# A change to a kernel

A Trainium2 kernel in raw Bass. Each change is traced through the code before it is run; then its result is given, and at the end why.

## The inputs

From the reference program:

~~~python
D_MODEL = 1024
BATCH = 1
SEQ = 512
DEPTH = 1
DEC_BATCH = 1
DEC_SEQ = 256
PAST_LEN = 128
SSM_EXPAND = 2
D_INNER = SSM_EXPAND * D_MODEL
SSM_HEAD_DIM = 64
SSM_HEADS = D_INNER // SSM_HEAD_DIM
SSM_GROUPS = 8
HEADS_PER_GROUP = SSM_HEADS // SSM_GROUPS
D_STATE = 128
CONV_K = 5
CHUNK = 128
CONV_CH = D_INNER + 2 * SSM_GROUPS * D_STATE
DT_MIN = 1e-3
DT_MAX = 1e-1
POOL_WIDTH = D_MODEL
POOL_WINDOWS = (2, 4, 8, 16)
POOL_GROUPS = len(POOL_WINDOWS)
POOL_GROUP_DIM = POOL_WIDTH // POOL_GROUPS
N_EXPERTS = 16
CAPACITY_FACTOR = 2
EXPERT_FF = 2816
EPS = 1e-6
IN_COLS = D_INNER + CONV_CH + 2 * SSM_HEADS + POOL_WIDTH + 2 * D_MODEL
kernel_name = "hybrid_ssd_pool_ec_encoder"
~~~

The reference program's inputs, by name, type and shape:

~~~text
x_prompt: float32 [1, 512, 1024]
x_sample: float32 [1, 256, 1024]
norm_mix_w: float32 [1, 1024]
w_in: float32 [1, 1024, 9280]
conv_w: float32 [1, 5, 4096]
conv_b: float32 [1, 4096]
dt_bias_f: float32 [1, 32]
dt_bias_b: float32 [1, 32]
a_log_f: float32 [1, 32]
a_log_b: float32 [1, 32]
d_skip: float32 [1, 32]
ssm_norm_w: float32 [1, 2048]
w_ssm_out: float32 [1, 2048, 1024]
w_pool: float32 [1, 4, 256, 256]
pool_scale: float32 [1, 1024]
w_o: float32 [1, 1024, 1024]
norm_ffn_w: float32 [1, 1024]
w_router: float32 [1, 1024, 16]
w_gate: float32 [1, 16, 1024, 2816]
w_up: float32 [1, 16, 1024, 2816]
w_down: float32 [1, 16, 2816, 1024]
norm_final_w: float32 [1024]
~~~

## The kernel

This version passes the check below. Parts that the changes do not touch are left out, as marked.

~~~python
from contextlib import ExitStack
import concourse.bass as bass
from concourse import mybir
# ... lines 4 to 9 stand in the diff
P = 128
D = 1024
KD = D // P
SEQS = (512, 256)
T = sum(SEQS)
NT = T // P
NTP = SEQS[0] // P
# ... lines 17 to 22 left out
CONV_IN = 2 + SEQS[0] + 4 + SEQS[1] + 2
CONV_OUT = CONV_IN - (TAPS - 1)
# ... lines 25 to 27 left out
POOL_AT = (PB, PB + SEQS[0] + PB)
POOL_IN = PB + SEQS[0] + PB + SEQS[1] + PB
# ... lines 30 to 34 left out
E = 16
CAPS = tuple(2 * s // E for s in SEQS)
SLOTS = sum(CAPS)
ROWS = 32 + E
FT = 2816 // P
UNITS = (2,) * 11
NU = len(UNITS)
RAW = 3
# ... lines 43 to 45 left out
UW = UT * P * (2 * KD + KD)
# ... lines 47 to 49 left out
DEC = 3
STATE_STEPS = ((0, 3), (1, 2), (2, 1), (4, 5))
STATE_FROM = (None, 0, 1, None)
# ... lines 53 to 62 left out
class Steps:
    def __init__(self, eng, sem, base=0):
        self.eng, self.sem, self.base, self.n = eng, sem, base, 0
    def __call__(self, ins):
        ins.then_inc(self.sem, 1)
        self.n += 1
        self.eng.wait_ge(self.sem, self.base + self.n)
class Alloc:
    def __init__(self, nc, ctx, held=None, cleared=()):
        self.nc, self.ctx, self.held, self.cleared = nc, ctx, held or ctx, list(cleared)
    def sb(self, name, shape, dt=F32):
        return self.ctx.enter_context(self.nc.sbuf_tensor(name, shape, dt))
    def ps(self, name, shape):
        return self.ctx.enter_context(self.nc.psum_tensor(name, shape, F32))
    def sem(self, name):
        return self.cleared.pop() if self.cleared else self.held.enter_context(self.nc.semaphore(name))
    def sems(self, *names):
        return [self.sem(n) for n in names]
def load_unit(sp, A, raw, s_raw, e, u):
    w = UNITS[u] * P * 3 * KD
    at = sum(UNITS[:u]) * P * 3 * KD * P
    slot = (NU * e + u) % RAW
    src = A["w_e"][e:e + 1, at:at + w * P].rearrange("e (p n) -> p (e n)", p=P)
    sp.dma_start(raw[:, slot, 0:w], src).then_inc(s_raw[slot], 16)
def mixer(nc, block, signals, A, cst, acs, ys, us, gx, h2, xa, prob, idx, held, e_raw, s_eraw):
    with ExitStack() as ctx:
        a = Alloc(nc, ctx, signals)
        ident, tri_f, tri_b, ones, neg_half = cst
        h_hi, h_lo, edge, pscale, nw, fo, raw, wx_hi, wx_lo = held
# ... lines 92 to 128 left out
        with ExitStack() as proj:
            up_a = Alloc(nc, proj)
            gt = up_a.sb("g_tab", [P, 2, 3, T])
            y_hi, y_lo = [None] * G, [None] * G
            y_hi[G - 1], y_lo[G - 1], y_hi[G - 2] = (up_a.sb(n, [P, 2, T], F32R) for n in ("y_hi7", "y_lo7", "y_hi6"))
            pool_room = up_a.sb("pool_room", [P, 1216])
            y_lo[G - 2] = up_a.sb("y_lo6", [P, 2, T], F32R)
            for g in range(G - 2):
                y_hi[g], y_lo[g] = (up_a.sb(f"{n}{g}", [P, 2, T], F32R) for n in ("y_hi", "y_lo"))
        rows_t = a.sb("rows", [P, KD * T])
        hhT = a.sb("hhT", [P, 2, KD, P])
        sq = a.sb("sq2", [P, D])
        wo_raw4 = a.sb("wo_raw4", [P, 1, D])
# ... lines 142 to 144 left out
        a.sb("rest", [P, (4864 - 4 * D - 4 * KD * E - 32 * 5) // 4])
        wo_hi_t, wo_lo_t = (a.sb(n, [P, KD - 2, D], F32R) for n in ("wo_hi", "wo_lo"))
# ... lines 147 to 159 stand in the diff
                        for w, t in ((wx_hi, wo_hi_t), (wx_lo, wo_lo_t)))
        xin, x2, hh = (rows_t[:, i * 2 * D:(i + 1) * 2 * D].rearrange("p (s n) -> p s n", s=2) for i in range(3))
# ... lines 162 to 168 left out
        pooled = [room[:, (2 + i) * 2 * POOL_IN:(2 + i) * 2 * POOL_IN + 2 * T].rearrange("p (s n) -> p s n", s=2)
# ... lines 170 to 178 left out
        p_bc = off_banks[:, 0:T]
# ... lines 180 to 191 left out
        p_s = pdg_bank
        m_par, s_ysp, s_wh, s_wl = a.sems("m_par", "s_ysp", "s_wh", "s_wl")
        s_raw = a.sems("s_raw0", "s_raw1")
        m_up = a.sems("m_up0", "m_up1")
        s_yld = a.sems(*[f"s_yld{g}" for g in range(G - 1)])
        s_gt = a.sems("s_gt0", "s_gt1")
        s_yh, s_yl, s_yl7, s_ga, s_gb, s_mg, s_mh, s_ml = a.sems(
            "s_yh", "s_yl", "s_yl7", "s_ga", "s_gb", "s_mg", "s_mh", "s_ml")
        s_bc = a.sems(*[f"s_bc{i}" for i in range(DEC)])
        s_zero, s_go, s_cpar, s_fe, s_head = a.sems("s_zero", "s_go", "s_cpar", "s_fe", "s_head")
        m_fo = a.sems("m_fo0", "m_fo1")
        s_upz, s_win, s_edge, s_pool, s_ph, s_pl = a.sems(
            "s_upz", "s_win", "s_edge", "s_pool", "s_ph", "s_pl")
        s_proj, s_pad, s_tap0, s_tap, s_conv, s_tanh, s_u = a.sems("s_proj", "s_pad", "s_tap0", "s_tap", "s_conv", "s_tanh", "s_u")
        s_zt, s_zs = a.sems("s_zt", "s_zs")
        s_tr, s_xb, s_cbm, s_ct, s_xw = a.sems("s_tr", "s_xb", "s_cbm", "s_ct", "s_xw")
        s_ust, s_stm, s_st = a.sems("s_ust", "s_stm", "s_st")
        s_rel, s_seg, s_exp, s_wf, s_wb, s_m, s_y = a.sems("s_rel", "s_seg", "s_exp", "s_wf", "s_wb", "s_m", "s_y")
        s_ycs, s_yc, s_yz = a.sems("s_ycs", "s_yc", "s_yz")
# ... lines 211 to 217 stand in the diff
        m_x = a.sems(*[f"m_x{c}" for c in range(NT)])
        m_small, m_const, m_acs = a.sems("m_small", "m_const", "m_acs")
        m_xT = a.sems(*[f"m_xT{k}" for k in range(KD)])
        s_ssq, s_rstd, s_rows, s_hT = a.sems("s_ssq", "s_rstd", "s_rows", "s_hT")
        s_dt, s_dve, s_act, s_cum, s_cumT, s_copy = a.sems("s_dt", "s_dve", "s_act", "s_cum", "s_cumT", "s_copy")
        s_hh, s_hl = a.sems("s_hh", "s_hl")
        s_neg, s_absv, s_ones, s_dA, s_de = a.sems("s_neg", "s_absv", "s_ones", "s_dA", "s_de")
        prepared = (*m_x, *m_xT, m_small, s_ssq, s_rstd, s_rows, s_hT, s_dt, s_dve, s_act, s_cum, s_cumT, s_copy,
# ... lines 226 to 283 left out
        def width(n):
            return 4 * P if ssm_weight(0) > n >= 8 * G - 2 and not isinstance(LAST[n - (8 * G - 2)], int) else KD * P
# ... lines 286 to 291 stand in the diff
                sp.dma_start(x_rows[:, c], A["x"][c]).then_inc(m_x[c], 16)
            for k in range(KD):
                if 1 <= k <= 2:
                    sp.dma_start(raw[:, k - 1], A["w_x"][0, k - 1]).then_inc(s_raw[k - 1], 16)
# ... lines 296 to 302 left out
            def load(n, src):
                if n >= 2:
                    sp.wait_ge(s_wl, n - 1)
                sp.dma_start(raw[:, n % 2, 0:width(n)], src).then_inc(s_raw[n % 2], 16)
# ... lines 307 to 332 left out
            sp.dma_start(wr[:], A["w_router"]).then_inc(m_c, 16)
            sp.dma_start(nffn_c[:], A["norm_ffn_c"]).then_inc(m_c, 16)
            sp.wait_ge(s_proj, summed(2 * KD - 1))
            for k in range(5, KD):
                sp.dma_start(wo_raw[k], A["w_o"][k]).then_inc(s_wo[k], 16)
            sp.wait_ge(s_ml, KD)
# ... lines 339 to 346 stand in the diff
                    sp.dma_start(xin[:, t % 2, :], A["x"][t + 2]).then_inc(s_x[t % 2], 16)
                if t == NT - 1:
                    sp.wait_ge(s_o, NT)
                    load_unit(sp, A, e_raw, s_eraw, 0, 0)
# ... lines 351 to 359 stand in the diff
                if not (is0(gs) and c < DEC):
                    pool.wait_ge(s_y, 6 * gs + (c - DEC + 1))
# ... lines 362 to 366 left out
            def ssd(gs):
# ... lines 368 to 371 left out
                for lo, hi in ((0, NTP), (NTP, NT)):
                    col = chunk_col(lo)
                    ins = pool.tensor_copy(ct[:, lo:hi, :].rearrange("p c n -> p (c n)"),
                                           u[:, 3, col:col + (hi - lo) * P])
                ins.then_inc(s_ct, 1)
# ... lines 377 to 410 left out
            def load_up(n):
# ... lines 412 to 414 left out
                for lo, hi, at in ((0, SEQS[0], POOL_AT[0]), (SEQS[0], T, POOL_AT[1])):
                    pool.dma_start(up[n % 2][:, :, at:at + hi - lo],
                                   us[2 * q:2 * q + 2, :, lo:hi].rearrange("i p t -> p i t")).then_inc(m_up[n % 2], 16)
# ... lines 418 to 464 left out
            pool.wait_ge(m_c, 32)
            pool.sem_inc(s_go, 1)
            pool.tensor_tensor(wr[:], wr[:], nffn_c[:].unsqueeze(2).to_broadcast([P, KD, E]), ALU.mult).then_inc(s_wrn, 1)
            pool.wait_ge(s_proj, summed(2 * KD - 1))
# ... lines 469 to 477 stand in the diff
                rs = Steps(pool, s_rs2, 2 * t)
                rs(pool.tensor_scalar(ssq_r[:, t:t + 1], ssq_r[:, t:t + 1], 1.0 / D, EPS, ALU.mult, ALU.add))
                rs(pool.tensor_tensor(rstd_r[:, t:t + 1], ssq_r[:, t:t + 1], neg_half[:, 0:1], ALU.pow))
        @block.scalar
        def _(act):
            def high(n):
                act.wait_ge(s_raw[n % 2], 16 * (n // 2 + 1))
                if before(n):
                    act.wait_ge(s_proj, before(n))
                act.activation(unit(n, 0), raw[:, n % 2, 0:width(n)], ACT.Copy).then_inc(s_wh, 1)
            def fill_out(k):
# ... lines 489 to 491 left out
                if k < 8:
                    act.activation(out_buf[out_slot(n)], pp[k % 2][:, 0:T], ACT.Copy).then_inc(s_fe, 1)
                else:
                    act.activation(out_buf[out_slot(n)], pp[n % 2][:, 0:T], ACT.Tanh, scale=0.5).then_inc(s_fe, 1)
# ... lines 496 to 541 left out
            def tanh_z(g, j):
                lo, hi = (0, NTP) if j == 4 else (NTP, NT)
                act.wait_ge(s_proj, projected(g, j))
                if not is0(g):
                    act.wait_ge(s_yz, 6 * g + (hi - NT))
# ... lines 547 to 556 left out
            def span(gs, c):
                act.wait_ge(s_bc[c % DEC], 16 * NT // DEC * gs + 16 * (c // DEC + 1))
                act.wait_ge(s_head, 1)
                for h in range(H):
                    ins = act.activation(dec[:, c % DEC, 0, h, :], dec[:, c % DEC, 0, h, :], ACT.Relu,
                                         scale=-1.0, bias=head_tab[:, gs, ACUM, c, h:h + 1])
                ins.then_inc(s_rel, 1)
# ... lines 564 to 566 left out
            def square(gs, c):
# ... lines 568 to 572 left out
                act.activation(sqj[:], y[:, c, :], ACT.Square, accum_out=ssq[:, c:c + 1]).then_inc(s_sq, 1)
# ... lines 574 to 589 left out
            def y_high_turned(c):
                g = G - 1
                act.wait_ge(s_yt, 6 * g + (c + 1))
                for i in range(2):
                    ins = act.activation(y_hi[g][:, i, c * P:(c + 1) * P], pyt7[c % 2][:, i * P:(i + 1) * P], ACT.Copy,
                                         scale=nw[:, 2 * g + i:2 * g + i + 1])
                ins.then_inc(s_yte, 1)
# ... lines 597 to 769 left out
            def wo_high(k):
                act.wait_ge(s_wo[k], 16)
                act.activation(wo_hi[k], wo_raw[k], ACT.Copy).then_inc(s_woh, 1)
            def row_square(t):
# ... lines 774 to 776 left out
                act.activation(sq[:], x2[:, t % 2, :], ACT.Square, accum_out=ssq_r[:, t:t + 1]).then_inc(s_sq2, 1)
# ... lines 778 to 782 left out
            def softmax_exp(t):
                act.wait_ge(s_nb, 1 if t < NTP else 2)
                act.activation(prob[:, t, :], p_l[:, t * E:(t + 1) * E], ACT.Exp, bias=mxl[:, t:t + 1],
                               scale=rstd_r[:, t:t + 1], accum_out=den[:, t:t + 1]).then_inc(s_e, 1)
            def sums_out(lo, hi):
                for d, sign in enumerate((1.0, -1.0)):
                    rows_d = slice(d * G * H, (d + 1) * G * H)
                    ins = act.activation(acT[rows_d, lo:hi].rearrange("r c l -> r (c l)"), p_T[rows_d, 0:(hi - lo) * P],
                                         ACT.Copy, scale=sign)
                ins.then_inc(s_copy, 1)
            act.dma_start(ident[:], A["ident"]).then_inc(m_const, 16)
# ... lines 794 to 798 left out
            for c in range(NT):
                act.wait_ge(m_x[c], 16)
                act.activation(x_rows[:, c, :], x_rows[:, c, :], ACT.Square, accum_out=ssq_x[:, c:c + 1]).then_inc(s_ssq, 1)
# ... lines 802 to 863 left out
        def _(pe):
# ... lines 865 to 903 left out
            def gate_rows(g, c):
                j, part = (4, c) if c < NTP else (5, c - NTP)
# ... lines 906 to 1069 left out
            def rows_out(t, k0, k1):
                if k0 == 0:
                    pe.wait_ge(*((s_ga, KD - 1 + t) if t < 2 else (s_x2, t - 1)))
                for k in range(k0, k1):
                    pe.wait_ge(s_ml, k + 1)
                    pe.wait_ge(*((s_wl, ssm_weight(2 * KD + k) + 1) if k < 2 else (s_wol, k - 1)))
# ... lines 1076 to 1089 left out
            def logits(t):
                pe.wait_ge(s_wrn, 1)
# ... lines 1092 to 1096 left out
            def residual():
# ... lines 1098 to 1119 left out
                pe.wait_ge(s_pr, 1)
                for b in range(NTP):
                    mm = pe.transpose(p_s[0:E, b * P:(b + 1) * P], prob[:, b, :], ident[:])
# ... lines 1123 to 1125 left out
                route(4)
                rows_out(5, 2, 4)
                logits(4)
# ... lines 1129 to 1141 stand in the diff
            keep_warm(8, pp[0][:, 0:P])
            pe.wait_ge(s_ones, 1)
            pe.wait_ge(s_rstd, 2)
            for c in range(NT):
                mm = pe.matmul(p_bc[:, c * P:(c + 1) * P], rstd_x[:, c:c + 1].to_broadcast([P, P]), ident[:],
# ... lines 1147 to 1150 left out
            for k in range(KD):
                pe.wait_ge(s_hl, k + 1)
                for j in range(2):
                    for n0, n1 in ((0, SEQS[0]), (SEQS[0], T)):
# ... lines 1155 to 1194 left out
        def _(dve):
# ... lines 1196 to 1200 left out
            def pool_sum(n, s):
# ... lines 1202 to 1210 left out
                src, dst = win[(s - 1) % 2] if s else up[n % 2], win[s % 2]
                sums(dve.tensor_tensor(dst[:, :, 0:length], src[:, :, 0:length], src[:, :, shift:shift + length],
                                       ALU.add))
            def pool_in(n):
# ... lines 1215 to 1217 left out
                src, src_in = win[q % 2], up[n % 2]
                dve.wait_ge(s_win, sum(x + 1 for x in POOL_ORDER[:n + 1]))
                for at, length in zip(POOL_AT, SEQS):
                    left = src[:, :, at - half:at]
                    ins = dve.tensor_tensor(left, left, edge[:, q, 0:half].unsqueeze(1).to_broadcast([P, 2, half]),
                                            ALU.mult)
                    if half > 1:
                        right = src[:, :, at + length - 2 * half + 1:at + length - half]
                        ins = dve.tensor_tensor(right, right,
                                                edge[:, q, half:w - 1].unsqueeze(1).to_broadcast([P, 2, half - 1]),
                                                ALU.mult)
                ins.then_inc(s_edge, 1)
                dve.wait_ge(s_edge, n + 1)
                for at, lo, length in zip(POOL_AT, (0, SEQS[0]), SEQS):
                    ins = dve.scalar_tensor_tensor(out=pooled[1 - q % 2][:, :, lo:lo + length],
                                                   in0=src[:, :, at - half:at - half + length], scalar=1.0 / w,
                                                   in1=src_in[:, :, at:at + length], op0=ALU.mult, op1=ALU.subtract)
                ins.then_inc(s_pool, 1)
# ... lines 1236 to 1239 left out
            def conv(g, j, k0=1, k1=TAPS):
                w0 = j * (TAPS + 1)
                for k in range(k0, k1):
# ... lines 1243 to 1246 left out
                    ins = dve.scalar_tensor_tensor(out=u[:, j, :], in0=pad[:, j % 2, k:k + CONV_OUT],
                                                   scalar=conv_tab[:, g, w0 + k:w0 + k + 1], in1=u[:, j, :],
                                                   op0=ALU.mult, op1=ALU.add)
                    ins.then_inc(s_tap if k < TAPS - 1 else s_conv, 1)
# ... lines 1251 to 1255 left out
            def gate(g, j):
                lo, hi = (0, NTP) if j == 4 else (NTP, NT)
# ... lines 1258 to 1267 left out
            def y_low_turned(c):
                g = G - 1
                dve.wait_ge(s_yte, 6 * g + (c + 1))
                for i in range(2):
                    ins = dve.scalar_tensor_tensor(out=y_lo[g][:, i, c * P:(c + 1) * P], in0=pyt7[c % 2][:, i * P:(i + 1) * P],
# ... lines 1273 to 1275 left out
                ins.then_inc(s_yl7, 1)
# ... lines 1277 to 1304 left out
            def weighted(gs, c):
                dve.wait_ge(s_wf, 6 * gs + (c + 1))
                for h in range(H):
                    ins = dve.scalar_tensor_tensor(out=mat[:, c, h, :], in0=cbm[:, c, 1, :],
                                                   scalar=head_tab[:, gs, DT, c, H + h:H + h + 1], in1=mat[:, c, h, :],
                                                   op0=ALU.mult, op1=ALU.add)
                ins.then_inc(s_wb, 1)
            def spans(gs, c):
                dve.wait_ge(s_rel, 6 * gs + (c + 1))
                for h in range(H):
                    ins = dve.scalar_tensor_tensor(out=dec[:, c % DEC, 0, h, :], in0=dec[:, c % DEC, 1, h, :],
                                                   scalar=head_tab[:, gs, ACUM, c, H + h:H + h + 1],
                                                   in1=dec[:, c % DEC, 0, h, :], op0=ALU.add, op1=ALU.max)
                ins.then_inc(s_seg, 1)
# ... lines 1319 to 1322 left out
            def carry(gs, k):
# ... lines 1324 to 1330 left out
                for d, c in enumerate(STATE_STEPS[k]):
                    ins = dve.tensor_tensor(heads(stt[:, d, :]), heads(st[:, STATE_FROM[k], d, :]),
                                            per_head(head_tab[:, gs, DC, c, d * H:(d + 1) * H]), ALU.mult)
                ins.then_inc(s_stm, 1)
# ... lines 1335 to 1337 left out
            def combine(gs, c, ycs):
# ... lines 1339 to 1341 left out
                for d in dirs:
                    ins = dve.tensor_tensor(heads(off[:, d, :]), heads(poff[:, d, :]),
                                            per_head(head_tab[:, gs, DS, c, d * H:(d + 1) * H]), ALU.mult)
                ins.then_inc(s_ycs, 1)
# ... lines 1346 to 1354 left out
            def normed(gs):
                dve.wait_ge(s_rs, 2 * gs + 2)
                dve.wait_ge(s_yz, 6 * gs + NT)
                for c in range(NT):
                    ins = dve.tensor_scalar(y[:, c, :], y[:, c, :], rstd[:, c:c + 1], None, ALU.mult)
                ins.then_inc(s_yn, 1)
# ... lines 1361 to 1515 left out
            def wo_low(k):
                dve.wait_ge(s_woh, k - 1)
                dve.tensor_tensor(wo_lo[k], wo_raw[k], wo_hi[k].bitcast(F32), ALU.subtract).then_inc(s_wol, 1)
            def add(t):
                dve.wait_ge(s_x[t % 2], 16 * (t // 2 + 1))
                dve.wait_ge(s_o, t + 1)
                if t >= 2:
                    dve.wait_ge(s_xa[t % 2], 16 * (t // 2))
# ... lines 1524 to 1526 left out
                dve.tensor_tensor(x2[:, t % 2, :], p_o[t % 2][:], xin[:, t % 2, :], ALU.add).then_inc(s_x2, 1)
            def norm(t):
# ... lines 1529 to 1535 stand in the diff
                                         in1=nffn[:], op0=ALU.mult, op1=ALU.mult).then_inc(s_h, 1)
            def softmax(part, between=None):
                lo, hi = (0, NTP) if part == 0 else (NTP, NT)
                dve.wait_ge(s_l, hi)
                dve.wait_ge(s_rs2, 2 * hi)
                dve.tensor_reduce(mxl[:, lo:hi], p_l[:, lo * E:hi * E].rearrange("p (t e) -> p t e", t=hi - lo),
                                  AX_X, ALU.max, negate=True).then_inc(s_mx, 1)
                dve.wait_ge(s_mx, part + 1)
                dve.tensor_tensor(mxl[:, lo:hi], mxl[:, lo:hi], rstd_r[:, lo:hi], ALU.mult).then_inc(s_nb, 1)
                if between:
                    between()
                dve.wait_ge(s_e, hi)
                dve.reciprocal(den[:, lo:hi], den[:, lo:hi]).then_inc(s_den, 1)
                dve.wait_ge(s_den, part + 1)
                if part:
                    dve.tensor_tensor(pblk[:, :, 32:ROWS], prob[:, lo:hi, :],
                                      den[:, lo:hi].unsqueeze(2).to_broadcast([P, hi - lo, E]), ALU.mult).then_inc(s_pb, 1)
                dve.tensor_tensor(prob[:, lo:hi, :], prob[:, lo:hi, :],
                                  den[:, lo:hi].unsqueeze(2).to_broadcast([P, hi - lo, E]), ALU.mult).then_inc(s_pr, 1)
            ch = Steps(dve, s_ch)
            def chosen(part):
                return ((slice(0, E), SEQS[0], CAPS[0]), (slice(32, ROWS), SEQS[1], CAPS[1]))[part]
            def values(part):
                r, n, _ = chosen(part)
                dve.wait_ge(s_init, 1)
# ... lines 1561 to 1584 stand in the diff
                norm(0)
                norm(1)
                add(2)
                norm(2)
                add(3)
                norm(3)
                softmax(0)
                values(0)
# ... lines 1593 to 1615 stand in the diff
            dve.wait_ge(m_const, 96)
            low(weight(0, 0))
            low(weight(0, 1))
# ... lines 1619 to 1685 left out
            dve.wait_ge(s_head, 1)
            for g in range(1, G):
# ... lines 1688 to 1694 stand in the diff
        ident, neg_half = cst[0], cst[4]
        wh = a.sb("wh", [P, 2, UW], F32R)
# ... lines 1697 to 1700 left out
        xe = a.sb("xe", [SLOTS, D + E])
# ... lines 1702 to 1707 left out
        ye = a.sb("ye", [SLOTS, D])
        nfin = a.sb("nfin", [P, D])
        tok = a.sb("tok", [SLOTS, T])
        hot = a.sb("hot", [SLOTS, T], F32R)
# ... lines 1712 to 1714 left out
        xf, of, spare = (raw[:, (NU * E + i) % RAW].rearrange("p (t n) -> p t n", t=NT) for i in range(3))
# ... lines 1716 to 1721 left out
        s_wh, s_wl, s_gu, s_dn, s_hid, s_t, s_hl, s_xl, s_ye, s_free = a.sems(
            "e_wh", "e_wl", "e_gu", "e_dn", "e_hid", "e_t", "e_hl", "e_xl", "e_ye", "e_free")
        s_tg, s_sg, s_hh, s_ig, s_is, s_g, s_xt, s_xh, s_sc, s_aff = a.sems(
            "e_tg", "e_sg", "e_hh", "e_ig", "e_is", "e_g", "e_xt", "e_xh", "e_sc", "e_aff")
        s_go = a.sem("e_go")
        f_x = a.sems(*[f"f_x{t}" for t in range(NT)])
        f_n, f_hot, f_idx, f_ya, f_yd, f_p, f_add, f_sq, f_rs, f_o, f_out = a.sems(
            "f_n", "f_hot", "f_idx", "f_ya", "f_yd", "f_p", "f_add", "f_sq", "f_rs", "f_o", "f_out")
        p_f = [t[:] for t in (p_x, gu_banks, h_banks, p_y, p_x, gu_banks)]
        W0 = 3 * RAW
# ... lines 1732 to 1738 left out
        def halves(t):
            return (slice(0, 512), slice(512, D)) if t == NT - 1 else (slice(0, D),)
# ... lines 1741 to 1746 left out
        def following(e, u):
            return (e + 1, 0) if u == NU - 1 else (e, u + 1)
# ... lines 1749 to 1754 stand in the diff
                n = NU * e + u
                sp.wait_ge(s_wh, 3 * n + 3)
# ... lines 1757 to 1762 stand in the diff
            sp.dma_start(tok[:], A["token"].partition_broadcast(SLOTS)).then_inc(f_n, 16)
            for e in range(1, E):
# ... lines 1765 to 1771 left out
            for t in range(NT):
                out, row = (outs[0], t * P) if t < NTP else (outs[1], (t - NTP) * P)
# ... lines 1774 to 1778 left out
        def _(pool):
            def gather(e):
# ... lines 1781 to 1783 left out
                pool.indirect_dma_start(xe[:], None, h2, bass.IndirectOffsetOnAxis(ap=idx_g[:, 0:1], axis=0))\
                    .then_inc(s_g, 16)
            def affinity(e):
                pool.wait_ge(s_xt, e + 1)
                pool.tensor_copy(aff[:, e:e + 1], xe[:, D + e:D + e + 1]).then_inc(s_aff, 1)
# ... lines 1789 to 1809 left out
            for t in range(NT):
                pool.wait_ge(f_sq, t + 1)
                rs = Steps(pool, f_rs, 2 * t)
                rs(pool.tensor_scalar(ssq[:, t:t + 1], ssq[:, t:t + 1], 1.0 / D, EPS, ALU.mult, ALU.add))
                rs(pool.tensor_tensor(rstd[:, t:t + 1], ssq[:, t:t + 1], neg_half[:, 0:1], ALU.pow))
        @block.scalar
        def _(act):
            def high(e, u, k):
                n = NU * e + u
                if k == 0:
                    act.wait_ge(s_raw[n % RAW], 16 * (n // RAW + 1))
                    act.wait_ge(s_gu, n + 1)
                if k == 2:
                    act.wait_ge(s_dn, n + 1)
                lo, hi, at = pieces(UNITS[u])[k]
                act.activation(wh[:, n % 2, at:at + hi - lo], raw[:, n % RAW, lo:hi], ACT.Copy).then_inc(s_wh, 1)
# ... lines 1826 to 1828 left out
            def result(e):
                act.wait_ge(s_ye, e + 1)
                act.wait_ge(s_aff, e + 1)
# ... lines 1832 to 1841 stand in the diff
                act.wait_ge(s_hid, n + 1)
                act.activation(tg[:, n % 2, 0:nt * P], p_gu[n % 2][0:SLOTS, 0:nt * P], ACT.Tanh, scale=0.5)\
                   .then_inc(s_tg, 1)
                if ahead:
                    high(*ahead, 2)
                if done is not None:
                    result(done)
                act.wait_ge(s_t, n + 3)
                act.wait_ge(s_dn, n + 1)
                act.activation(hh[:, n % 2, 0:nt * SLOTS], p_h[n % 2][:, 0:nt * SLOTS], ACT.Copy)\
                   .then_inc(s_hh, 1)
            def expert(e, side, last):
                for u in range(1, NU):
                    unit(e, u, None if last and u == NU - 1 else following(e, u))
                    if u == TURN_AT and not last:
                        tokens(e + 1, 1 - side)
                if not last:
                    unit(e + 1, 0, following(e + 1, 0), done=e)
# ... lines 1860 to 1867 left out
            def square(t):
                act.wait_ge(*summed_row(t))
# ... lines 1870 to 1882 stand in the diff
            for t in range(NT):
                square(t)
        @block.vector
        def _(dve):
            def low(e, u, k):
                n = NU * e + u
                lo, hi, at = pieces(UNITS[u])[k]
                to = slice(at, at + hi - lo)
                dve.wait_ge(s_wh, 3 * n + (W0 + k + 1))
                dve.tensor_tensor(wl[:, n % 2, to], raw[:, n % RAW, lo:hi], wh[:, n % 2, to].bitcast(F32),
# ... lines 1893 to 1897 left out
            def unit(e, u, ahead=None):
                n = NU * e + u
                nt = UNITS[u]
                w = nt * P
                if ahead:
                    low(*ahead, 0)
                    low(*ahead, 1)
                dve.wait_ge(s_tg, n + 1)
                dve.scalar_tensor_tensor(out=tg[:, n % 2, 0:w], in0=tg[:, n % 2, 0:w], scalar=1.0,
                                         in1=p_gu[n % 2][0:SLOTS, 0:w], op0=ALU.add, op1=ALU.mult)\
                   .then_inc(s_sg, 1)
                dve.wait_ge(s_sg, n + 1)
                dve.wait_ge(s_t, n + 1)
                dve.scalar_tensor_tensor(out=hid[:, n % 2, 0:w], in0=tg[:, n % 2, 0:w], scalar=0.5,
                                         in1=p_gu[n % 2][0:SLOTS, w:2 * w], op0=ALU.mult, op1=ALU.mult)\
                   .then_inc(s_hid, 1)
                if ahead:
                    low(*ahead, 2)
                dve.wait_ge(s_hh, n + 1)
                dve.tensor_tensor(hl[:, n % 2, 0:nt * SLOTS], p_h[n % 2][:, 0:nt * SLOTS],
                                  hh[:, n % 2, 0:nt * SLOTS].bitcast(F32), ALU.subtract).then_inc(s_hl, 1)
# ... lines 1919 to 1927 left out
            def places():
# ... lines 1929 to 1931 left out
                dve.tensor_scalar(hot[:], tok[:], idx_f[:], None, ALU.is_equal).then_inc(f_hot, 1)
# ... lines 1933 to 1943 left out
            def norm(t):
                dve.wait_ge(f_rs, 2 * t + 2)
                dve.wait_ge(*summed_row(t))
# ... lines 1947 to 1953 stand in the diff
            dve.sem_inc(s_xl, 1)
            for k in range(3):
                low(0, 0, k)
            tokens(0, 0)
            unit(0, 0, following(0, 0))
# ... lines 1959 to 1969 left out
        def _(pe):
# ... lines 1971 to 2009 left out
            def tokens(e):
                pe.wait_ge(s_g, 16 * e + 16)
                pe.wait_ge(s_xl, e + 1)
                for k in range(KD):
                    mm = pe.transpose(turned[:, k, :], xe[:, k * P:(k + 1) * P],
                                      ident[0:SLOTS, 0:SLOTS])
                mm.then_inc(s_xt, 1)
            def expert(e, side, last):
                for u in range(NU):
                    ahead = None if last and u == NU - 1 else following(e, u)
                    to = 1 - side if u == NU - 1 else side
                    if ahead:
                        gate_up(*ahead, to, 0)
                    turn(e, u)
                    if ahead:
                        gate_up(*ahead, to, 1)
# ... lines 2026 to 2032 stand in the diff
            for _ in range(15):
                pe.matmul(p_y[:, 0:P], ident[:], ident[:], start=True, stop=True)
            tokens(0)
            for _ in range(10):
                pe.matmul(p_y[:, 0:P], ident[:], ident[:], start=True, stop=True)
# ... lines 2038 to 2041 left out
            def rows(t):
                pe.wait_ge(f_x[t], 16)
                for half in range(2):
                    cols = slice(half * 512, (half + 1) * 512)
                    pe.matmul(p_f[t][:, cols], ident[:], xf[:, t, cols], start=True, stop=False)
            def placed(t):
                for half in range(2):
# ... lines 2049 to 2051 left out
                    for i, part in enumerate((ye_hi, ye_lo)):
# ... lines 2053 to 2068 left out
def build(nc, A, outs):
    acs = nc.dram_tensor("acs", (G * 2 * H, T), F32).ap()
    ys = nc.dram_tensor("ys", (G, P, 2, T), F32).ap()
    us = nc.dram_tensor("us", (KD, P, T), F32).ap()
    gx = nc.dram_tensor("gx", (KD, 3, P, T), F32).ap()
    h2 = nc.dram_tensor("h2", (T, D + E), F32).ap()
    xa = nc.dram_tensor("xa", (T, D), F32).ap()
    with ExitStack() as signals, ExitStack() as ctx, nc.Block() as block:
        a = Alloc(nc, ctx, signals)
        cst = [a.sb(n, [P, P]) for n in ("ident", "tri_f", "tri_b", "ones")] + [a.sb("neg_half", [P, NT])]
        idx = a.sb("idx", [SLOTS, E], I32)
        prob = a.sb("prob", [P, NT, E])
# ... lines 2081 to 2091 left out
        raw = a.sb("raw", [P, RAW, UW])
        s_raw = a.sems(*[f"e_raw{i}" for i in range(RAW)])
        with ExitStack() as behind:
            Alloc(nc, behind).sb("behind", [P, held_size // 4 - RAW * UW])
            cleared, mixed = mixer(nc, block, signals, A, cst, acs, ys, us, gx, h2, xa, prob, idx, held, raw, s_raw)
        experts(nc, block, signals, cleared, mixed, A, cst, raw, s_raw, h2, xa, idx, outs)
def kernel(**inputs):
# ... lines 2099 to 2121 left out
    conv_tab = np.concatenate([cx, cb, cc], axis=2).transpose(3, 1, 2, 0).reshape(P, G, -1)
    nw = w["ssm_norm_w"][0].reshape(G, 2, P).transpose(2, 0, 1)
    skip = np.broadcast_to(w["d_skip"][0].reshape(1, G, H), (P, G, H))
    gate = w["w_gate"][0].reshape(E, KD, P, FT, P)
    up = w["w_up"][0].reshape(E, KD, P, FT, P)
    down = w["w_down"][0].reshape(E, FT, P, D)
    w_e = np.empty((E, P * FT * P * 3 * KD), np.float32)
    t0 = at = 0
    for nt in UNITS:
        gu = np.stack([gate[:, :, :, t0:t0 + nt], up[:, :, :, t0:t0 + nt]], axis=3)
        gu = gu.transpose(0, 2, 1, 3, 4, 5).reshape(E, P, -1)
        dn = down[:, t0:t0 + nt].transpose(0, 2, 1, 3).reshape(E, P, -1)
        unit = np.concatenate([gu, dn], axis=2).reshape(E, -1)
        w_e[:, at:at + unit.shape[1]] = unit
        at += unit.shape[1]
        t0 += nt
    tri = np.tri(P, dtype=np.float32)
    edge = np.ones((NQ, WINDOWS[-1]), np.float32)
    for q, win in enumerate(WINDOWS):
# ... lines 2141 to 2149 stand in the diff
        "norm_mix": w["norm_mix_w"][0].reshape(KD, P).T,
        "w_dt": dtw.transpose(0, 1, 3, 2, 4).reshape(P, KD, NH),
        "dt_bias": by_head(w["dt_bias_f"][0], w["dt_bias_b"][0]),
        "a_log": by_head(w["a_log_f"][0], w["a_log_b"][0]),
        "w_x": np.concatenate([np.concatenate([xs, b, c], axis=3).transpose(2, 3, 0, 1, 4).reshape(G, 4, P, -1),
# ... lines 2155 to 2159 left out
        "w_g": np.concatenate(pool_in, axis=3).transpose(2, 3, 0, 1, 4).reshape(NQ, 6, P, -1),
        "w_s": w["w_ssm_out"][0].reshape(2, KD, P, KD, P).transpose(3, 0, 2, 1, 4).reshape(2 * KD, P, -1),
        "w_p": w["w_pool"][0].reshape(NQ, 2, P, 2 * P).transpose(0, 2, 1, 3).reshape(NQ, P, -1),
        "pool_scale": w["pool_scale"][0].reshape(KD, P).T,
        "w_o": w["w_o"][0].reshape(KD, P, D),
        "norm_ffn": w["norm_ffn_w"][0],
        "norm_ffn_c": w["norm_ffn_w"][0].reshape(KD, P).T,
        "w_router": w["w_router"][0].reshape(KD, P, E).transpose(1, 0, 2),
        "w_e": w_e,
        "norm_final": w["norm_final_w"],
        "ident": np.eye(P, dtype=np.float32),
# ... lines 2171 to 2177 stand in the diff
    arrays = {f"in_{k}": np.ascontiguousarray(v) for k, v in arrays.items()}
    A = {k[3:]: nc.dram_tensor(k, v.shape, _mybir.dt.from_np(v.dtype), kind="ExternalInput").ap()
         for k, v in arrays.items()}
    outs = [nc.dram_tensor(f"out_{i}", (1, s, D), F32, kind="ExternalOutput").ap() for i, s in enumerate(SEQS)]
    build(nc, A, outs)
    r = _run(nc, [arrays], core_ids=[0])
    return tuple(r.results[0][f"out_{i}"] for i in range(len(SEQS)))
~~~

## The check

Each version is built for the chip and then run in the instruction-level simulator with its race detector on. The run must end, and the outputs must be finite and agree with the reference within bounds. A version can fail by a data race, a semaphore race, a deadlock, NaN or inf, wrong values, a read of memory that it has not written, or a refusal by the build. The simulator fills memory that was never written with NaN and refuses most reads of bytes that still belong to an earlier tile.

## Change 1, to the kernel above

~~~diff
--- before.py
+++ after.py
@@ -4,6 +4,7 @@
 F32 = mybir.dt.float32
 F32R = mybir.dt.float32r
 I32 = mybir.dt.int32
+U32 = mybir.dt.uint32
 ALU = mybir.AluOpType
 ACT = mybir.ActivationFunctionType
 AX_X = mybir.AxisListType.X
@@ -147,13 +148,10 @@
         nffn = a.sb("nffn", [P, D])
         wo_raw57 = a.sb("wo_raw57", [P, 3, D])
         pblk = a.sb("pblk", [P, NT - NTP, ROWS])
-        pt, left, work = (a.sb(n, [ROWS, SEQS[0]]) for n in ("pt", "left", "work"))
+        pt, left = (a.sb(n, [ROWS, SEQS[0]]) for n in ("pt", "left"))
         tops = a.sb("tops", [ROWS, CAPS[0]])
-        over = a.sb("over", [ROWS, CAPS[0]])
-        gt_m, eq_m, rank, one = (a.sb(n, [ROWS, SEQS[0]]) for n in ("gt_m", "eq_m", "rank", "one"))
-        tids = a.sb("tids", [ROWS, SEQS[0]])
+        place = a.sb("place", [ROWS, CAPS[0]], U32)
         picks = a.sb("picks", [ROWS, CAPS[0]])
-        above = a.sb("above", [ROWS, 1])
         wo_raw23 = a.sb("wo_raw23", [P, 2, D])
         wo_raw = [None, None, wo_raw23[:, 0], wo_raw23[:, 1], wo_raw4[:, 0], *(wo_raw57[:, i] for i in range(3))]
         wo_hi, wo_lo = ([w[:, 0], w[:, 1], *(t[:, k] for k in range(KD - 2))]
@@ -211,7 +209,8 @@
         s_sq, s_rs, s_yn, s_yt, s_yte = a.sems("s_sq", "s_rs", "s_yn", "s_yt", "s_yte")
         s_wo = [None, None, *a.sems(*[f"r_wo{k}" for k in range(2, KD)])]
         s_x, s_xa, s_h2 = (a.sems(f"{n}0", f"{n}1") for n in ("r_x", "r_xa", "r_h2"))
-        m_c, m_n, m_pr, s_woh, s_wol, s_wrn, s_init = a.sems("r_c", "r_n", "r_pr", "r_woh", "r_wol", "r_wrn", "r_init")
+        m_c, m_n, m_pr, m_pr2, s_woh, s_wol, s_wrn, s_init = a.sems(
+            "r_c", "r_n", "r_pr", "r_pr2", "r_woh", "r_wol", "r_wrn", "r_init")
         s_o, s_x2, s_sq2, s_rs2, s_h, s_t, s_ht, s_l, s_mx, s_nb, s_e, s_den, s_pr = a.sems(
             "r_o", "r_x2", "r_sq", "r_rs", "r_h", "r_t", "r_ht", "r_l", "r_mx", "r_nb", "r_e", "r_den", "r_prob")
         s_pb, s_pt, s_cp, s_ch, s_picks, s_ia, s_idx = a.sems("c_pb", "c_pt", "c_cp", "c_ch", "c_picks", "c_ia", "c_idx")
@@ -286,6 +285,8 @@
         OUTPUTS = last_outputs("p0") + 2
         def unit(n, half):
             return ((wz_hi, wz_lo) if parted(n) else (wx_hi, wx_lo))[half][:, n % 2, 0:width(n)]
+        def probs_of(lo, hi):
+            return h2[lo * P:hi * P, D:D + E].rearrange("(c p) e -> p c e", p=P)
         @block.sync
         def _(sp):
             for c in range(NT):
@@ -339,8 +340,10 @@
             for t in range(2):
                 sp.dma_start(xin[:, t, :], A["x"][t]).then_inc(s_x[t], 16)
             sp.dma_start(nffn[:], A["norm_ffn"].partition_broadcast(P)).then_inc(m_n, 16)
-            sp.dma_start(tids[:], A["tids"]).then_inc(m_n, 16)
             for t in range(NT):
+                if t == NT - 1:
+                    sp.wait_ge(s_pr, 1)
+                    sp.dma_start(probs_of(0, NTP), prob[:, 0:NTP]).then_inc(m_pr, 16)
                 sp.wait_ge(s_x2, t + 1)
                 sp.dma_start(xa[t * P:(t + 1) * P, :], x2[:, t % 2, :]).then_inc(s_xa[t % 2], 16)
                 if t + 2 < NT:
@@ -351,9 +354,8 @@
                 sp.wait_ge(s_h, t + 1)
                 sp.dma_start(h2[t * P:(t + 1) * P, 0:D], hh[:, t % 2, :]).then_inc(s_h2[t % 2], 16)
             sp.wait_ge(s_pr, 2)
-            sp.dma_start(h2[:, D:D + E].rearrange("(c p) e -> p c e", p=P), prob[:]).then_inc(m_pr, 16)
-            for u in range(1, RAW):
-                load_unit(sp, A, e_raw, s_eraw, 0, u)
+            sp.dma_start(probs_of(NTP, NT), prob[:, NTP:NT]).then_inc(m_pr2, 16)
+            load_unit(sp, A, e_raw, s_eraw, 0, 1)
         @block.gpsimd
         def _(pool):
             def load_bc(gs, c):
@@ -469,9 +471,6 @@
             pool.sem_inc(s_go, 1)
             for sem in prepared:
                 pool.sem_clear(sem)
-            pool.memset(one[:], 1.0)
-            pool.memset(pt[:], -1.0)
-            pool.memset(work[:], 0.0)
             pool.memset(pblk[:], -1.0).then_inc(s_init, 1)
             for t in range(NT):
                 pool.wait_ge(s_sq2, t + 1)
@@ -1129,13 +1128,14 @@
                 rows_out(5, 4, KD)
                 route(5)
                 logits(5)
+                pe.wait_ge(s_cp, 1)
+                pe.wait_ge(s_picks, 1)
+                pe.transpose(p_s[0:CAPS[0], 256:256 + E], picks[0:E, :], ident[0:E, 0:E])
                 pe.wait_ge(s_pb, 1)
-                pe.wait_ge(s_cp, 1)
                 for b in range(NT - NTP):
                     mm = pe.transpose(p_s[0:ROWS, b * P:(b + 1) * P], pblk[:, b, :], ident[:])
                 mm.then_inc(s_pt, 1)
-                pe.wait_ge(s_picks, 1)
-                pe.transpose(p_s[0:CAPS[0], 256:256 + E], picks[0:E, :], ident[0:E, 0:E])
+                pe.wait_ge(s_picks, 2)
                 pe.matmul(p_s[CAPS[0]:SLOTS, 256:256 + E], picks[32:ROWS, 0:CAPS[1]], ident[32:ROWS, 32:ROWS],
                           start=True, stop=True).then_inc(s_ia, 1)
             pe.wait_ge(m_const, 96)
@@ -1529,7 +1529,7 @@
                 dve.wait_ge(s_rs2, 2 * t + 2)
                 dve.wait_ge(s_x2, t + 1)
                 if t == 0:
-                    dve.wait_ge(m_n, 32)
+                    dve.wait_ge(m_n, 16)
                 if t >= 2:
                     dve.wait_ge(s_h2[t % 2], 16 * (t // 2))
                 dve.scalar_tensor_tensor(out=hh[:, t % 2, :], in0=x2[:, t % 2, :], scalar=rstd_r[:, t:t + 1],
@@ -1561,24 +1561,23 @@
                 dve.wait_ge(s_pt, part + 1)
                 dve.tensor_copy(pt[r, 0:n], p_s[r, 0:n]).then_inc(s_cp, 1)
                 dve.wait_ge(s_cp, part + 1)
+            def top(part, i):
+                r, n, _ = chosen(part)
+                ch(dve.max(tops[r, 8 * i:8 * i + 8], (left if i else pt)[r, 0:n]))
+            def found(part, i):
+                r, n, _ = chosen(part)
+                ch(dve.max_index(place[r, 8 * i:8 * i + 8], tops[r, 8 * i:8 * i + 8], (left if i else pt)[r, 0:n]))
+            def dropped(part, i):
+                r, n, _ = chosen(part)
+                ch(dve.match_replace(left[r, 0:n], tops[r, 8 * i:8 * i + 8], (left if i else pt)[r, 0:n], -2.0))
             def best(part, i):
-                r, n, cap = chosen(part)
-                src = left if i else pt
-                ch(dve.max(tops[r, 8 * i:8 * i + 8], src[r, 0:n]))
-                if 8 * (i + 1) < cap:
-                    ch(dve.match_replace(left[r, 0:n], tops[r, 8 * i:8 * i + 8], src[r, 0:n], -2.0))
-            def taken(part):
-                r, n, cap = chosen(part)
-                thr = tops[r, cap - 1:cap]
-                ch(dve.tensor_scalar(over[r, 0:cap], tops[r, 0:cap], thr, 0.0, ALU.is_gt, ALU.add, accum_out=above[r]))
-                ch(dve.tensor_scalar(above[r], above[r], -1.0, float(cap), ALU.mult, ALU.add))
-                ch(dve.tensor_scalar(eq_m[r, 0:n], pt[r, 0:n], thr, None, ALU.is_equal))
-                ch(dve.tensor_scalar(gt_m[r, 0:n], pt[r, 0:n], thr, None, ALU.is_gt))
-                ch(dve.tensor_tensor_scan(rank[r, 0:n], one[r, 0:n], eq_m[r, 0:n], 0.0, ALU.mult, ALU.add))
-                ch(dve.scalar_tensor_tensor(out=eq_m[r, 0:n], in0=rank[r, 0:n], scalar=above[r], in1=eq_m[r, 0:n],
-                                            op0=ALU.is_le, op1=ALU.mult))
-                ch(dve.tensor_tensor(gt_m[r, 0:n], gt_m[r, 0:n], eq_m[r, 0:n], ALU.add))
-                ch(dve.tensor_tensor(work[r, 0:n], gt_m[r, 0:n], tids[r, 0:n], ALU.mult))
+                top(part, i)
+                found(part, i)
+                if 8 * (i + 1) < chosen(part)[2]:
+                    dropped(part, i)
+            def numbered(part):
+                r, _, cap = chosen(part)
+                dve.tensor_scalar(picks[r, 0:cap], place[r, 0:cap], float(part * SEQS[0]), None, ALU.add).then_inc(s_picks, 1)
             def residual():
                 add(0)
                 add(1)
@@ -1593,23 +1592,21 @@
                 best(0, 0)
                 add(4)
                 best(0, 1)
-                best(0, 2)
                 norm(4)
-                for i in range(3, CAPS[0] // 8):
+                for i in range(2, 5):
                     best(0, i)
+                top(0, 5)
                 add(5)
-                taken(0)
+                found(0, 5)
+                dropped(0, 5)
+                best(0, 6)
+                best(0, 7)
+                numbered(0)
                 softmax(1, lambda: norm(5))
                 values(1)
                 for i in range(CAPS[1] // 8):
                     best(1, i)
-                taken(1)
-                for i in range(CAPS[0] // 8):
-                    ins = dve.max(picks[:, 8 * i:8 * i + 8], work[:])
-                    if i < CAPS[0] // 8 - 1:
-                        ch(ins)
-                        ch(dve.match_replace(work[:], picks[:, 8 * i:8 * i + 8], work[:], -2.0))
-                ins.then_inc(s_picks, 1)
+                numbered(1)
                 dve.wait_ge(s_ia, 1)
                 dve.tensor_copy(idx[:], p_s[0:SLOTS, 256:256 + E]).then_inc(s_idx, 1)
                 dve.wait_ge(s_idx, 1)
@@ -1688,7 +1685,7 @@
                 both(g, g - 1)
             last(G - 1)
             residual()
-        return prepared, ((s_idx, 1), *((sem, 16 * NT // 2) for sem in (*s_xa, *s_h2)), (m_pr, 16))
+        return prepared, (*((sem, 16 * NT // 2) for sem in (*s_xa, *s_h2)), (s_idx, 1), (m_pr, 16), (m_pr2, 16))
 def experts(nc, block, signals, cleared, mixed, A, cst, raw, s_raw, h2, xa, idx, outs):
     with ExitStack() as ctx:
         a = Alloc(nc, ctx, signals, cleared)
@@ -1749,6 +1746,9 @@
         def listed(engine):
             for sem, count in mixed:
                 engine.wait_ge(sem, count)
+        def stored(engine):
+            for sem, count in mixed[:4]:
+                engine.wait_ge(sem, count)
         @block.sync
         def _(sp):
             def load(e, u):
@@ -1757,6 +1757,9 @@
                 sp.wait_ge(s_wl, 3 * n + 3)
                 load_unit(sp, A, raw, s_raw, e, u)
             listed(sp)
+            sp.wait_ge(s_g, 16)
+            for u in range(2, RAW):
+                load_unit(sp, A, raw, s_raw, 0, u)
             for u in range(RAW, NU):
                 load(0, u)
             sp.dma_start(nfin[:], A["norm_final"].partition_broadcast(P)).then_inc(f_n, 16)
@@ -1832,10 +1835,10 @@
                 act.wait_ge(s_dn, NU * e + (NU + 2))
                 act.wait_ge(s_free, e + 1)
                 act.activation(ye[:], p_y[0:SLOTS, :], ACT.Copy, scale=aff[:, e:e + 1]).then_inc(s_ye, 1)
-            def unit(e, u, ahead=None, done=None):
+            def unit(e, u, ahead=None, done=None, ready=False):
                 n = NU * e + u
                 nt = UNITS[u]
-                if ahead:
+                if ahead and not ready:
                     high(*ahead, 0)
                     high(*ahead, 1)
                 act.wait_ge(s_gu, n + 3)
@@ -1870,13 +1873,15 @@
                 if t:
                     act.wait_ge(f_sq, t)
                 act.activation(sqf, total(t), ACT.Square, accum_out=ssq[:, t:t + 1]).then_inc(f_sq, 1)
-            listed(act)
+            stored(act)
             act.sem_inc(s_ye, 1)
             act.sem_inc(s_wh, W0)
             for k in range(3):
                 high(0, 0, k)
+            high(0, 1, 0)
             tokens(0, 0)
-            unit(0, 0, following(0, 0))
+            high(0, 1, 1)
+            unit(0, 0, following(0, 0), ready=True)
             for e in range(E):
                 expert(e, e % 2, e == E - 1)
             last_result()
@@ -1947,7 +1952,6 @@
                 for cols in halves(t):
                     dve.scalar_tensor_tensor(out=of[:, t, cols], in0=total(t)[:, cols], scalar=rstd[:, t:t + 1],
                                              in1=nfin[:, cols], op0=ALU.mult, op1=ALU.mult).then_inc(f_o, 1)
-            listed(dve)
             dve.sem_inc(s_wl, W0)
             dve.sem_inc(s_hid, 2)
             dve.sem_inc(s_hl, 2)
@@ -2026,7 +2030,6 @@
                     down(e, u)
                     if u == TURN_AT - 1 and not last:
                         tokens(e + 1)
-            listed(pe)
             pe.sem_inc(s_gu, 2)
             pe.sem_inc(s_dn, 2)
             pe.sem_inc(s_t, 2)
@@ -2141,9 +2144,6 @@
         half = win // 2
         edge[q, 0:half] = win / (np.arange(half) + half)
         edge[q, half:win - 1] = win / (win - 1 - np.arange(half - 1))
-    tids = np.zeros((32 + E, SEQS[0]), np.float32)
-    tids[0:E] = np.arange(SEQS[0])
-    tids[32:, 0:SEQS[1]] = np.arange(SEQS[0], T)
     arrays = {
         "x": x.reshape(NT, P, D),
         "xT": x.T.reshape(KD, P, T),
@@ -2171,7 +2171,6 @@
         "tri_f": tri.T,
         "tri_b": tri,
         "edge": edge.reshape(-1),
-        "tids": tids,
         "token": np.arange(T, dtype=np.float32),
     }
     nc = _bacc.Bacc("TRN2", target_bir_lowering=False, num_devices=1)
~~~

### Trace

1. The hunks, in order.
- A `U32` alias is added.
- `work`, `over`, `gt_m`, `eq_m`, `rank`, `one`, `tids` and `above` go, and `place` [48, 64] uint32 comes. The later allocations `tops`, `picks` and `wo_raw23` move down.
- `m_pr2` is added, and `probs_of` gives a column slice of `h2`.
- SP drops the `tids` load, stores `prob` in two parts, and after the second part preloads only unit 1.
- Pool drops three memsets.
- PE moves the picks transpose ahead of the `pblk` transposes.
- DVE waits `m_n` at 16 and selects with `max_index`, through `top`/`found`/`dropped`/`numbered`.
- `mixed` is reordered. `stored` is its first four entries, and DVE and PE lose `listed`.
- SP loads unit 2 after `s_g` 16. ACT runs `high(0, 1, 0)` and `high(0, 1, 1)` early.
- The host `tids` array goes.

2. Selection operands. `tops`, `pt` and `left` are fp32, and `place` is uint32 in SBUF. The first trip is `max(tops[0:16, 0:8], pt)`, `max_index(place[0:16, 0:8], tops, pt)`, then `match_replace(left, tops, pt, -2.0)`. A middle trip, i=5, reads `left` as i=4 left it: `top(0, 5)`, `add(5)`, `found`, `dropped`. The last, i=7, has 8*8 = 64 equal to the cap and drops nothing. Each goes through `ch`, which waits for its own increment. `found` always precedes the drop, so the value it looks for is still there.

3. Does `numbered` give the old numbers? Part 0 adds 0.0 and part 1 adds 512.0 to the uint32 index, which is small enough to be exact in fp32. The old `tids` gave the same ids. The order in a slot list is now by probability, but each expert's gather and scatter take the same column of `idx`, and for the last expert `hot` compares `tok` with `idx_f`, so order does not matter.

4. Are unwritten rows read? With the memsets of `pt` and `work` gone, rows 16 to 31 are unset. All readers use rows 0:16 or 32:48, and PE reads `picks[0:E, :]` and `picks[32:ROWS, 0:CAPS[1]]`. Part 0 writes 64 columns and part 1 writes 32. `pblk` is still set, with `s_init`. This closes.

5. PE order. PE waits `s_cp` 1 and `s_picks` 1, both from DVE before `softmax(1)`. Could that be a cycle? `numbered(0)` follows `add(5)`, which needs `s_o` 6 from `rows_out(5, 4, KD)`, and that is earlier on PE. `softmax(1)` needs `s_l` 6 from `logits(5)`, also earlier. `values(1)` needs `s_pt` 2, which PE reaches after `s_pb`, and then PE waits `s_picks` 2. No cycle.

6. Does the early result survive in `p_s`? It lies in partitions 0:64, columns 256:272. The `pblk` transposes write columns 0:256. By the Trainium skill's PSUM page the first matmul's flag clears bits, not data. The later matmul writes partitions 64:96. DVE's `values(1)` copy finishes before `s_picks` 2, so that access does not meet it.

7. The probability stores. `prob[:, 0:NTP]` is stored after `s_pr` 1, while `softmax(1)` and the remaining exponentials touch tiles 4 and 5 only. The stores fill columns 1024:1040, and `hh` fills 0:1024. `listed` waits for both `m_pr` and `m_pr2`. `m_n` now has one increment, and 16 matches it.

8. ACT after `stored`. It waits the two `s_xa` and two `s_h2` at 48 each. `high(0, 1, 0)` has n=1: `s_raw[1]` at 16 comes from the preload, `s_gu` 2 from PE's `sem_inc`. `unit(..., ready=True)` skips only pieces 0 and 1, so `s_wh` still counts pieces in order. Unit 2 is loaded after `s_g` 16, and `load(0, 3)` waits `s_wh` 12. The counts close.

9. Clears. Pool clears `prepared` before `s_init`, DVE waits `s_init` in `values`, and PE waits `s_pb` after it. ACT's `stored` reaches Pool through `s_rs2`, `s_h` and `s_h2`. The cleared semaphores stay ordered without `listed`.

10. PE without `listed`. After `s_ia` PE goes to the warming matmuls on `p_y[:, 0:P]`, while DVE may still copy `p_s[0:SLOTS, 256:256 + E]` into `idx`. Formerly `s_idx` stood between. If `p_y` takes the bank of `pdg_bank`, this is a bank conflict; the PSUM allocations are left out, so this stays open.

11. The shifted allocation, in bytes per partition from the base of `proj`.
- `gt` is 18432, three y tiles 18432, `pool_room` 4864, `y_lo6` 6144, twelve tiles for g=0..5 73728. The end is 121600, and `y_hi5` is 109312..115456, `y_lo5` 115456..121600.
- The residual set: `rows_t` 24576, `hhT` 8192, `sq` 4096 reach 36864. `wo_raw4` through `rest` fill the 4864 of `pool_room`, as the size of `rest` implies, to 41728. `wo_hi_t` and `wo_lo_t` add 49152, to 90880. `nffn` gives 94976, `wo_raw57` 107264, `pblk` 107648.
- Before: `pt`, `left`, `work` 113792, `tops` and `over` 114304, four tiles 122496, `tids` 124544, `picks` 124800, `above` at least 4. `wo_raw23` began above 124800, past the y tiles.
- After: `pt`, `left` 111744, `tops` 112000, `place` 112256, `picks` 112512. `wo_raw23` is 112512..120704, inside `y_hi5` and `y_lo5`.

12. Is the load of `wo_raw23` ordered after the last read of those y tiles? SP prints `sp.wait_ge(s_proj, summed(2 * KD - 1))` and then loads only `range(5, KD)`, the tile `wo_raw57` that already lay on the y tiles. After that come `sp.wait_ge(s_ml, KD)` and the `xin` loads; k=2 and 3 are not among them. `w_s` is indexed by output block and half, and its last unit takes the second half of the y channels, which contains g=5. So y5 is live until `summed(2 * KD - 1)`.

13. The issue of k=2 and 3 is left out. On SP it can only stand before that wait, next to the `wr` and `nffn_c` loads; on ACT it could stand elsewhere. The grouping points the same way: tiles 5 to 7 wait for y, while 2 and 3 had a separate tile beyond y, and the diff adds no wait for the move. A DMA write into `y_hi5`/`y_lo5` while PE still reads them for the projection would be unordered.

14. Other bytes: if both stages start at one base, `wh` covers 0..49152, and `rows_t`, `hhT`, `sq`, `wo_raw4` and part of `wo_hi_t` are among what lies there. The stores in `stored`, with `s_h` 6 behind `s_l` 6, cover those readers. `pt` at 107648 lies outside.

15. Weighing. Selection, counts and the semaphore order hold. The first danger is the load of `wo_raw23` into live y tiles, met before the residual begins; second is the `p_y` warming against the `idx` copy. Both are races, and both hang on lines left out. The forecast is a data race on the y tiles, with moderate confidence.

Verdict before the run: it fails with a data race (chance of passing: 40 in 100).

### Result

The version failed with a data race.

~~~text
RaceCondition: Single-core race (core 0)
READ(y_lo5) without proper synchronization with prior op WRITE(wo_raw23) that updates r_wo2 to 16, but this READ only waited on r_wo2 >= 0. The prior op is SDMA packets on HWDGE queue of SP (qSPDynamicHW) engines 0,1,2,3,4,5,6,7,8,9,10,11,12,13,14,15 (#114 on engine 0).
Prior Instruction I-261 :  SP DMACopy wait:S[m_fo1]>=128 out=[dt.float32@wo_raw23_set:[[2048, 128], [1, 1024]]] in=[dt.float32@in_w_o_set+262144:[[1024, 128], [1, 1024]]] queue=qSPDynamicHW mode=Copy oob_is_err=True cce_op=AluOpType.bypass single_packet=False ant_dge_precooked=True  update:S[r_wo2]+=16
Current Instruction I-8716 :  PE Matmult out=[dt.float32@pp1_set:[[1024, 128], [1, 512]]] in=[dt.float32r@y_lo5_set:[[1536, 128], [1, 512]], dt.float32r@wx_hi_set+1280:[[2048, 128], [1, 128]]] start_tensor_calc=False stop_tensor_calc=False tile_size=(128, 128) tile_position=(0, 0) 
~~~

## Trying a fix

Steps 11 to 13 found it: PE I-8716 reads `y_lo5`, while SP's load I-261 into `wo_raw23` raises `r_wo2` unobserved by that read. The removed tiles lowered `wo_raw23`. Restoring its old offset also clears `y_hi5`; a wait would delay the load.

~~~diff
--- before.py
+++ after.py
@@ -153,4 +153,6 @@
         place = a.sb("place", [ROWS, CAPS[0]], U32)
         picks = a.sb("picks", [ROWS, CAPS[0]])
+        a.sb("gap", [ROWS, 3 * D])
+        a.sb("gap_end", [ROWS, 1])
         wo_raw23 = a.sb("wo_raw23", [P, 2, D])
         wo_raw = [None, None, wo_raw23[:, 0], wo_raw23[:, 1], wo_raw4[:, 0], *(wo_raw57[:, i] for i in range(3))]
~~~

The gap adds 12288 bytes, so 112512 becomes 124800, and `gap_end` takes the slot of `above`. `wo_raw23` returns to its old offset, past 121600, and the space total equals the passing kernel's. No count changes. The remaining risk is the open point of step 10: PE's warming on `p_y` may meet the `idx` copy out of `p_s`, which this run ended too early to show. Chance of passing: 77 in 100.

The patched version passed the check.

The patched version passed, so `wo_raw23` past byte 121600 cures the fault: its bytes and those of the y tiles no longer overlap, and no wait is added. It gives up the space that the deleted tiles had freed there. The step 10 doubt named in the forecast drew no objection from the check. The patched version was not run on a chip.

## Why change 1 failed

The rule that decides the case comes from the message and the code: a buffer laid over bytes of an earlier tile needs its first write ordered after the last use of that tile. In the passing kernel the early load of `wo_raw23` had no such ordering against `y_hi5` and `y_lo5` and was protected from them by its address alone.

A chip could give wrong values. The Trainium skill's overview has the engines synchronize only through semaphores, and its DMA page has a DMA's data ordered only by its completion semaphore. The two tiles' lifetimes overlap, so the projection may read raw weights (inferred, not run on a chip).

The trace in hindsight. The forecast before the run was right. Steps 11 and 12 decided it: the byte sums hold, and g=5 is read until the last `w_s` unit. Step 11 takes the small tiles of the left-out lines from the size of `rest`; the overlap that the message reports fits its sums.

Step 13 rested on left-out lines, since the k=2 load is not printed; the message confirms SP as the issuer and shows the wait `S[m_fo1]>=128`. Step 10 also rested on unprinted PSUM allocations. Its doubt about the `p_y` warming against the `idx` copy concerns lines that the patched version still has, and the check does not object to them there.

To carry over. When a change deletes, adds or resizes tiles in a stacked allocation laid over an earlier stage's buffers, recompute every later tile's byte range. For each tile that now lands on older buffers, look for what orders its first write after their last use, directly or through a chain of waits, and check an early DMA load above all.
